# A change to a kernel

A Trainium2 kernel in raw Bass. Each change is traced through the code before it is run; then its result is given, and at the end why.

## The inputs

From the reference program:

~~~python
D_MODEL = 1024
BATCH = 1
SEQ = 512
DEPTH = 1
N_META = 16
BLOCK_Q = 128
A_HEADS = 8
A_HEAD_DIM = 64
A_WIDTH = A_HEADS * A_HEAD_DIM
IDX_HEADS = 8
IDX_DIM = 64
TOPK_MAX = 256
B_HEADS = 8
B_NOPE = 64
B_ROPE = 32
B_V = 64
B_WIDTH = B_HEADS * B_V
Q_LORA = 256
KV_LORA = 128
ROPE_THETA = 10000.0
REL_BUCKETS = 32
REL_MAX_DIST = 128
D_MIX = A_WIDTH + B_WIDTH
IN_SPLITS = (
    A_WIDTH,
    A_WIDTH,
    A_WIDTH,
    A_WIDTH,
    IDX_HEADS * IDX_DIM,
    IDX_DIM,
    IDX_HEADS,
    Q_LORA,
    KV_LORA,
    B_ROPE,
    B_WIDTH,
)
D_IN = sum(IN_SPLITS)
IN_OFFSETS = tuple(int(v) for v in np.cumsum(IN_SPLITS)[:-1])
ALPHA = (2.0 * DEPTH) ** 0.25
BETA = (8.0 * DEPTH) ** -0.25
LN_EPS = 1e-5
RMS_EPS = 1e-6
NEG = float(np.finfo(np.float32).min)
kernel_name = "hymba_dsa_mla_deepnorm"
_drawn_inputs = setup_inputs
def setup_inputs(seed: int = 0) -> dict:
    key = jax.random.key(seed)
    ks = jax.random.split(key, 16)
    f32 = jnp.float32
    nrm = lambda k, shape: jax.random.normal(k, shape, dtype=f32)
    return {
        "x": nrm(ks[0], (BATCH, SEQ, D_MODEL)),
        "meta_tokens": nrm(ks[1], (N_META, D_MODEL)),
        "ln_emb_g": 1.0 + 0.02 * nrm(ks[2], (D_MODEL,)),
        "ln_emb_b": 0.02 * nrm(ks[3], (D_MODEL,)),
        "w_in": nrm(ks[4], (DEPTH, D_MODEL, D_IN)) * D_MODEL ** -0.5,
        "w_uq": nrm(ks[5], (DEPTH, Q_LORA, B_HEADS * (B_NOPE + B_ROPE))) * Q_LORA ** -0.5,
        "q_norm_g": 1.0 + 0.02 * nrm(ks[6], (DEPTH, Q_LORA)),
        "w_ukv": nrm(ks[7], (DEPTH, KV_LORA, B_HEADS * (B_NOPE + B_V))) * KV_LORA ** -0.5,
        "kv_norm_g": 1.0 + 0.02 * nrm(ks[8], (DEPTH, KV_LORA)),
        "rel_bias": 0.2 * nrm(ks[9], (REL_BUCKETS, A_HEADS)),
        "w_out": nrm(ks[10], (DEPTH, D_MIX, D_MODEL)) * (D_MIX ** -0.5) * BETA,
        "ln_post_g": 1.0 + 0.02 * nrm(ks[11], (DEPTH, D_MODEL)),
        "ln_post_b": 0.02 * nrm(ks[12], (DEPTH, D_MODEL)),
    }
def setup_inputs(seed=0):
    import zlib
    import numpy as np
    out = dict(_drawn_inputs(seed))
    spreads = {}
    factors = {'ln_emb_g': 2.732,
     'ln_emb_b': 2.824,
     'q_norm_g': 8.0,
     'kv_norm_g': 8.0,
     'rel_bias': 8.0,
     'ln_post_g': 2.829,
     'ln_post_b': 2.887}
    for name, (base, spread) in spreads.items():
        noise = np.random.default_rng([zlib.crc32(name.encode()), seed]).standard_normal(out[name].shape)
        drawn = base * np.exp(spread * noise) if base else spread * noise
        out[name] = __import__('jax').numpy.asarray(drawn.astype(out[name].dtype))
    for name, factor in factors.items():
        out[name] = (out[name] * factor).astype(out[name].dtype)
    return out
~~~

## The kernel

This version passes the check below. Parts that the changes do not touch are left out, as marked.

~~~python
import math
from contextlib import ExitStack
import concourse.bass as bass
import concourse.mybir as mybir
import numpy as np
F32 = mybir.dt.float32
F32R = mybir.dt.float32r
BF16 = mybir.dt.bfloat16
ALU = mybir.AluOpType
ACT = mybir.ActivationFunctionType
AX_X = mybir.AxisListType.X
P = 128
D = 1024
DC = D // P
META = 16
NQ = 512
T = META + NQ
QT = NQ // P
TILES = [(4, META), (0, P), (1, P), (2, P), (3, P)]
HEADS = 8
HD = 64
PAIRS = HEADS // 2
ROPE = 32
QL = 256
KVL = 128
TOPK = 128
PICKED = TOPK - META
ROUNDS = PICKED // 8
SWAP = [*range(16, 32), *range(16)]
BUCKETS = 32
ALPHA = 2.0 ** 0.25
LN_EPS = 1e-5
RMS_EPS = 1e-6
SCALE_A = HD ** -0.5
SCALE_B = (HD + ROPE) ** -0.5
SCALE_W = HEADS ** -0.5
MASKED = float(2.0 ** 100)
FUTURE = -1e38
TAKEN = -3.4e38
QA, KA, VA, GA, QI, KI, WI, CQ, CKV, KPE, GB = 0, 512, 1024, 1536, 2048, 2560, 2624, 2632, 2888, 3016, 3048
CHUNKS = [(128 * j, min(128, T - 128 * j)) for j in range(5)]
KEYS = [r if j < QT else 2 * r for j, (t0, r) in enumerate(CHUNKS)]
NK = [META + 128 * (i + 1) for i in range(QT)]
POFF = [0, 144, 416, 816]
PW = 1344
SOFF = [800, 0, 1024, 272]
UNITS = [[3, 1, 0], [2]]
CO = [0, 512, 912, 1184, 1328]
IOFF = [896, 1024, 512, 0]
IW = 1280
VECW = 656
RING = 4
RAW = 3
BLOCKS = [("cq", 0), ("cq", 1), ("ckv", 0), ("kk", 0), ("qi", 0), ("qi", 1), ("gate", 0), ("gate", 1), ("qi", 2),
# ... lines 55 to 59 left out
EXTRA = [("out", 4), ("out", 5)]
NB = {b: n for n, b in enumerate(BLOCKS)}
UPQ = [(("uv", 0), 4), (("uqk", 2), 0), (("uqk", 2), 2), (("uqk", 2), 4)]
UPK = [(("uv", 0), 6), (("uv", 0), 7), (("uqk", 2), 6), (("uqk", 2), 7)]
SLOT, PREV = [], []
# ... lines 65 to 70 left out
    SLOT.append(_pos % RING)
    PREV.append(_owner.get(_pos % RING))
    _owner[_pos % RING] = len(SLOT) - 1
    _pos += 1
LOW_BY_DVE = [b in (("out", 0), ("out", 2), ("out", 4)) for b in BLOCKS]
FIRST_BLOCKS = 2
DIRECT = (0,)
HIGH_AT = [sum(2 if n in DIRECT else 1 for n in range(u + 1)) for u in range(DC)]
def last_reader(b):
    kind, n = BLOCKS[b]
    return {"ckv": ("ckv", 0, 1), "kk": ("kk", 0, 1),
            "uqpe": ("qpe", 1, 0), "uv": ("kn", 1, 1), "uqk": ("kn", 3, 1), "va": ("va", n // 2, 4),
            "ka": ("ka", n, 1), "out": ("out", n, 3)}.get(kind, (kind, n, 0))
def schedule():
    order, loaded = [], [0]
    def need(block, extra=0):
        while loaded[0] < len(BLOCKS) and (loaded[0] <= NB[block] or extra):
            prev = PREV[loaded[0]]
            if (prev is not None and ("J",) + last_reader(prev) not in order
                    or BLOCKS[loaded[0]] in EXTRA and ("S", 2 * HEADS - 1) not in order):
                assert loaded[0] > NB[block], (block, BLOCKS[prev])
                break
            extra -= loaded[0] > NB[block]
            order.append(("W", loaded[0]))
            loaded[0] += 1
    def job(kind, n=0, m=0, extra=1):
        block = {"cq": ("cq", 1), "ckv": ("ckv", 0), "kk": ("kk", 0), "qpe": ("uqpe", 0), "uv": ("uv", 0),
                 "qn": UPQ[n % PAIRS][0], "kn": UPK[n % PAIRS][0], "va": ("va", 2 * n + 1)}.get(kind, (kind, n))
        need(block)
        order.append(("J", kind, n, m))
        need(block, extra)
# ... lines 102 to 121 left out
    def pick(count):
        for _ in range(min(count, len(halves))):
            order.append(("TOPK", *halves.pop(0)))
# ... lines 125 to 218 left out
    for half in range(2):
# ... lines 220 to 236 left out
ORDER = schedule()
JOBS = [s[1:] for s in ORDER if s[0] == "J"]
NJ = {j: n for n, j in enumerate(JOBS)}
LAST_PIECES = [(0, 448), (448, 832), (832, D)]
TAIL = min(n for n, j in enumerate(JOBS) if j[0] == "out" and j[1] >= 4)
FRONT = range(NJ["uv", 0, 0], NJ["va", 0, 0] + 1)
def bank_of(j):
    if j in FRONT:
        n = (0, 2, 3, 1)[(j - FRONT[0]) % 4]
        return n if n >= 2 else (FRONT[0] + n) % 2
    if j >= TAIL:
        n = (j - TAIL) % 4
        return n if n >= 2 else (TAIL + n) % 2
    return j % 2
BANK = [bank_of(j) for j in range(len(JOBS))]
PRIOR = [max([i for i in range(j) if BANK[i] == BANK[j]], default=None) for j in range(len(JOBS))]
EMPTY = {"cq": (1, 0), "ckv": (1, 0), "kk": (4, 2), "qi": (1, 1), "gate": (1, 0), "qpe": (0, 2), "uv": (1, 0),
         "qn": (1, 1), "kn": (1, 1), "va": (1, 0), "qa": (2, 2), "ka": (4, 4), "out": (0, 1), "tq": (2, 0)}
BY_ACT, BY_DVE = [0], [0]
# ... lines 256 to 258 left out
BLOCK_OF = {"cq": lambda n, m: [("cq", 0), ("cq", 1)], "ckv": lambda n, m: [("ckv", 0)],
# ... lines 260 to 262 left out
MIXED = [s[1] for s in ORDER if s[0] == "MIX"]
LAST_JOB = [NJ[last_reader(_b)] for _b in range(len(BLOCKS))]
LAST_IN_JOB = max(n for n, j in enumerate(JOBS) if j[0] not in ("out", "tq"))
DROP_ROUNDS = (P - PICKED) // 8
TOPK_HALF = [lambda r: (3,), lambda r: (0, 1, 2) if r < DROP_ROUNDS else (1, 2)]
def topk_count(r, half):
    return 2 * sum(len(TOPK_HALF[half](n)) for n in range(r))
def build(nc, x, meta, ln_emb_g, ln_emb_b, rel_bias, ln_post_g, ln_post_b, weights, gains, onehot, cos_t,
          sin_t, out):
    vec_dram = nc.dram_tensor("bias_vector", (HEADS, VECW), F32, kind="Internal").ap()
    bias_dram = nc.dram_tensor("bias_by_distance", (HEADS, P, VECW), F32, kind="Internal").ap()
    ctx = ExitStack()
    with ctx:
        def sb(name, shape, dt=F32, into=None):
            return (into or ctx).enter_context(nc.sbuf_tensor(name, shape, dt))
        def sem(name):
            return ctx.enter_context(nc.semaphore(name))
        res = sb("res", [P, QT, D])
        hh = sb("hh", [P, DC, T], F32R)
        hl = sb("hl", [P, DC, T], F32R)
        raw = sb("raw", [P, RAW, DC, P])
        wh = sb("wh", [P, DC, RING * P], F32R)
# ... lines 285 to 305 left out
        mv = sb("mv", [P, 5, 2])
        rstd = sb("rstd", [P, 5])
# ... lines 308 to 313 left out
        gcol, bcol = gain[:, 0:DC], gain[:, DC:2 * DC]
# ... lines 315 to 334 left out
        bias = sb("bias", [P, 4, T], into=sparse)
# ... lines 336 to 352 left out
        ps_s = ctx.enter_context(nc.psum_tensor("ps_s", [P, 1536], F32))
        ps_t = ctx.enter_context(nc.psum_tensor("ps_t", [P, 1024], F32))
        ps_o = ctx.enter_context(nc.psum_tensor("ps_o", [P, 512], F32))
        ps_j = ctx.enter_context(nc.psum_tensor("ps_j", [P, 2, 512], F32))
        x_in = [sem(f"x_in{t}") for t in range(5)]
        par_in = sem("par_in")
# ... lines 359 to 361 left out
        raw_in = [sem(f"raw_in{s}") for s in range(RAW)]
# ... lines 363 to 368 left out
        made = sem("made")
        w_low = sem("w_low")
        w_low_dve = sem("w_low_dve")
        w_high = sem("w_high")
        w_high_dve = sem("w_high_dve")
        w_high_pool = sem("w_high_pool")
        xn_dve = sem("xn_dve")
        xn_act = sem("xn_act")
        first_in = [sem(f"first_in{b}") for b in range(FIRST_BLOCKS)]
        scaled = sem("scaled")
        res_done = sem("res_done")
        zeroed = sem("zeroed")
        stats = sem("stats")
        root = sem("root")
        xn_done = sem("xn_done")
        x_t = sem("x_t")
        h_aff = sem("h_aff")
        h_aff_act = sem("h_aff_act")
        h_high = sem("h_high")
# ... lines 388 to 392 left out
        meta_s = sem("meta_s")
# ... lines 394 to 398 left out
        vec_cp = sem("vec_cp")
# ... lines 400 to 437 left out
        def hbank(c):
            return (ps_s[:, 512:1024], ps_o[:, :], ps_t[:, 512:1024], ps_s[:, 1024:1536])[c % 4]
        def unit(u):
            i, a = u % 4, u // 4
            return (2 * i, 2 * i + 1), slice(META + 256 * a, META + 256 * a + 256)
        def ibank(h, u):
            w = (512, 512, 256)[u]
            if h % 2 == 0:
                return ps_s[:, 512 * u:512 * u + w]
            return ps_o[:, 0:w] if u == 2 else ps_t[:, 512 * u:512 * u + w]
        def job_bank(j):
            if BANK[j] >= 2:
                return ps_t[:, 512 * BANK[j] - 1024:512 * BANK[j] - 512]
            return ps_j[:, BANK[j], :]
        def vec_bank(n):
            return (ps_s[0:HEADS, 0:512], ps_t[0:HEADS, P:P + VECW - 512])[n]
        def mixed(low_, c):
            if c < 4:
                return (hl if low_ else hh)[:, c, 0:NQ]
            return (mbl if low_ else mbh)[:, c - 4, :]
        def cells(buf, b):
            kind = BLOCKS[b][0]
            rows = 4 if kind == "uqpe" else DC
            cols = {"kk": HD + ROPE + HEADS}.get(kind, P)
            return buf[:, 0:rows, 0:cols]
        def raw_of(b):
            return cells(raw[:, b % RAW, :, :], b)
        def ring_of(high, b):
            buf, slot = (wh if high else wl), SLOT[b]
            if slot >= RING:
                buf, slot = (wxh if high else wxl), slot - RING
            return cells(buf[:, :, slot * P:slot * P + P], b)
        def low_made(eng, b):
            eng.wait_ge(w_low, max(LOW_BY_DVE[:b + 1].count(False), FIRST_BLOCKS) + 4 - FIRST_BLOCKS)
            if any(LOW_BY_DVE[:b + 1]):
                eng.wait_ge(w_low_dve, LOW_BY_DVE[:b + 1].count(True))
        def slot_free(eng, b):
            if PREV[b] is not None:
                eng.wait_ge(job_mm, LAST_JOB[PREV[b]] + 1)
            if SLOT[b] >= RING:
                eng.wait_ge(s_min, 8 * HEADS)
        def high_made(eng, b):
            eng.wait_ge(w_high, b + 1 - FIRST_BLOCKS)
        def low_part(eng, b, done):
            high_made(eng, b)
            slot_free(eng, b)
            eng.tensor_tensor(ring_of(False, b), raw_of(b), ring_of(True, b).bitcast(F32),
                              ALU.subtract).then_inc(done, 1)
        def high_part(act, b):
            act.wait_ge(raw_in[b % RAW], 16 * (b // RAW + 1))
            slot_free(act, b)
            act.activation(ring_of(True, b), raw_of(b), ACT.Copy).then_inc(w_high, 1)
        def q_free(act, kind, n):
            if kind == "qi" and n >= 2:
                act.wait_ge(i_mm, 3 * (n - 1))
            if kind == "qa":
                act.wait_ge(i_mm, 3 * PAIRS)
                if n >= 2:
                    act.wait_ge(s_mm, 2 * (HEADS + 2 * n - 2))
        def k_free(act, n):
            if n:
                act.wait_ge(s_mm, 2 * (HEADS + 2 * n))
            else:
                act.wait_ge(s_mm, 2 * HEADS)
                act.wait_ge(job_mm, NJ["kn", PAIRS - 1, 1] + 1)
                act.wait_ge(rope_t, 2)
                act.wait_ge(low_dve, 3)
                act.wait_ge(kp, 5)
                act.wait_ge(qpe_in, 32 * PAIRS)
        block = ctx.enter_context(nc.Block())
        @block.sync
        def _(sp):
            sp.dma_start(x_meta, meta).then_inc(x_in[4], 16)
            def tile_in(t):
                sp.dma_start(res[:, t, :], x[0, t * P:(t + 1) * P, :]).then_inc(x_in[t], 16)
            tile_in(0)
            tile_in(1)
            sp.dma_start(gain[:, :], gains).then_inc(par_in, 16)
            sp.dma_start(rb[:, :], rel_bias).then_inc(par_in, 16)
            sp.dma_start(oh_sb, onehot).then_inc(oh_in, 16)
            tile_in(2)
            for half in range(2):
                c = slice(4 * half, 4 * half + 4)
                for b in range(FIRST_BLOCKS):
                    sp.dma_start(raw[:, b, c, :], weights[b, :, c, :]).then_inc(raw_in[b] if half else first_in[b], 16)
            tile_in(3)
            for b in range(FIRST_BLOCKS, len(BLOCKS)):
                if b >= RAW:
                    low_made(sp, b - RAW)
                sp.dma_start(raw_of(b), cells(weights[b], b)).then_inc(raw_in[b % RAW], 16)
                if b == 5:
                    sp.dma_start(cos_sb[:, :], cos_t).then_inc(tab_in, 16)
                    sp.dma_start(sin_sb[:, :], sin_t).then_inc(tab_in, 16)
                if b == 3:
                    sp.wait_ge(x_t, 1)
                    sp.dma_start(emb_g, ln_emb_g.partition_broadcast(P)).then_inc(emb_in, 16)
                    sp.dma_start(emb_b, ln_emb_b.partition_broadcast(P)).then_inc(emb_in, 16)
# ... lines 535 to 537 left out
            for t in range(QT - 1):
                sp.wait_ge(y_pool, t + 1)
                sp.dma_start(out[0, t * P:(t + 1) * P, :], res[:, t, :]).then_inc(y_out, 16)
            for n in (0, 2):
                a, b = LAST_PIECES[n]
                sp.wait_ge(y_done, n + 1)
                sp.dma_start(out[0, NQ - P:NQ, a:b], res[:, QT - 1, a:b]).then_inc(y_out, 16)
            sp.wait_ge(y_out, 16 * (QT + 2))
        @block.gpsimd
        def _(pool):
# ... lines 548 to 560 left out
            pool.affine_select(out=ci[:, NQ - P:NQ], in_=ci[:, NQ - P:NQ], compare_op=ALU.is_ge, fill=FUTURE,
                               base=0, pattern=[[-1, P]], channel_multiplier=1).then_inc(made, 1)
            for i in range(QT):
                last = mask[:, POFF[i] + NK[i] - 144:POFF[i] + NK[i]]
                pool.affine_select(out=last, in_=last, compare_op=ALU.is_ge, fill=MASKED, base=META,
                                   pattern=[[-1, 144]], channel_multiplier=1).then_inc(made, 1)
            def first_high(n):
                pool.wait_ge(raw_in[0] if n else first_in[0], 16)
                c = slice(4 * n, 4 * n + 4)
                pool.tensor_copy(wh[:, c, 0:P], raw[:, 0, c, :]).then_inc(w_high_pool, 1)
            first_high(0)
            first_high(1)
            for n in range(4):
                c = slice(2 * n, 2 * n + 2)
                pool.wait_ge(w_high_pool, n // 2 + 1)
                pool.wait_ge(w_high_dve, n // 2 + 1)
                pool.tensor_tensor(wl[:, c, 0:2 * P].rearrange("p c (b n) -> p b c n", b=2), raw[:, 0:2, c, :],
                                   wh[:, c, 0:2 * P].rearrange("p c (b n) -> p b c n", b=2).bitcast(F32),
                                   ALU.subtract).then_inc(w_low, 1)
            for stage, *arg in ORDER:
                if stage == "W":
                    if arg[0] > 1 and not LOW_BY_DVE[arg[0]]:
                        low_part(pool, arg[0], w_low)
                elif stage == "RES":
                    t = arg[0] // 2
                    pool.wait_ge(emb_in, 32)
                    pool.wait_ge(x_t, DC + 1)
                    if arg[0] % 2 == 0:
                        pool.tensor_tensor(res[:, t, :], res[:, t, :], emb_g, ALU.mult).then_inc(res_done, 1)
                    else:
                        pool.wait_ge(res_done, 2 * t + 1)
                        pool.tensor_tensor(res[:, t, :], res[:, t, :], emb_b, ALU.add).then_inc(res_done, 1)
                elif stage == "KPE":
                    k0, k1 = k_b[HD:HD + ROPE, 0, :], k_b[HD:HD + ROPE, 1, :]
# ... lines 595 to 597 left out
                    pool.wait_ge(tab_in, 32)
                    pool.tensor_tensor(k1, k1, cos_sb[HD:HD + ROPE, :], ALU.mult).then_inc(kp, 1)
                    pool.tensor_tensor(k0, k0, sin_sb[HD:HD + ROPE, :], ALU.mult).then_inc(kp, 1)
                    pool.wait_ge(kp, 3)
                    pool.tensor_tensor(k0, k0, k1, ALU.add).then_inc(kp, 1)
                    pool.wait_ge(kp, 4)
                    pool.tensor_copy(k1, k0).then_inc(kp, 1)
# ... lines 605 to 637 left out
                elif stage == "LNC" and arg[0] == QT - 2:
# ... lines 639 to 641 left out
                    pool.wait_ge(xn_done, t + 1)
                    pool.tensor_tensor(y, y, post_b, ALU.add).then_inc(y_pool, 1)
                elif stage == "LNC" and arg[0] < QT - 1:
                    t = arg[0]
                    y = res[:, t, :]
                    pool.wait_ge(post_in, 32)
                    pool.wait_ge(xn_done, t + 1)
                    pool.tensor_tensor(y, y, post_g, ALU.mult).then_inc(ln_pool, 1)
                    pool.wait_ge(ln_pool, t + 1)
                    pool.tensor_tensor(y, y, post_b, ALU.add).then_inc(y_pool, 1)
        @block.scalar
        def _(act):
            def spread_bias(h):
                src = bass.AP(bias_dram.tensor, h * P * VECW, [[VECW - 1, P], [1, T]])
                if h >= 4:
                    act.wait_ge(folded, QT * (h - 3))
                act.dma_start(bias[:, h % 4, :], src).then_inc(bias_in[h], 16)
            def deviation(n):
                t, r = TILES[n]
                act.wait_ge(stats, n + 1)
                act.activation(rstd[0:r, t:t + 1], mv[0:r, t, 1:2], ACT.Sqrt, bias=eps_ln[0:r, 0:1]).then_inc(root, 1)
            def normal(n, need):
                t, r = TILES[n]
                src = x_meta if t == 4 else res[:, t, :]
                act.wait_ge(shift, need)
                act.activation(src, src, ACT.Identity, bias=nmr[0:r, t:t + 1],
                               scale=rstd[0:r, t:t + 1]).then_inc(xn_act, 1)
            def high(u):
                chunks, s = unit(u)
                act.wait_ge(x_t, u + 2)
                for n, c in enumerate(chunks):
                    half = hbank(u)[:, 256 * n:256 * n + 256]
                    if u in DIRECT:
                        act.activation(hh[:, c, s], half, ACT.Identity, bias=bcol[:, c:c + 1],
                                       scale=gcol[:, c:c + 1]).then_inc(h_high, 1)
                    else:
                        act.activation(half, half, ACT.Identity, bias=bcol[:, c:c + 1],
                                       scale=gcol[:, c:c + 1]).then_inc(h_aff_act, 1)
                if u not in DIRECT:
                    act.wait_ge(h_aff_act, 2 * sum(n not in DIRECT for n in range(u + 1)))
                    act.activation(hh[:, chunks[0]:chunks[1] + 1, s], hbank(u).rearrange("p (c n) -> p c n", c=2),
                                   ACT.Copy).then_inc(h_high, 1)
            deviation(0)
            normal(0, 2)
            deviation(1)
            normal(1, 4)
            deviation(2)
            act.wait_ge(par_in, 32)
            high(0)
            deviation(3)
            high(1)
            high(2)
            deviation(4)
            high(3)
            high(4)
            high_part(act, 2)
            high(5)
            high(6)
            high(7)
            for stage, *arg in ORDER:
                if stage == "W":
                    if arg[0] >= 3:
                        high_part(act, arg[0])
                elif stage == "J":
# ... lines 706 to 710 left out
                    if kind == "cq":
                        act.activation(cq_t[:, n, :], bank, ACT.Copy).then_inc(job_act, 1)
                        act.wait_ge(job_act, BY_ACT[j + 1])
                        act.activation(cqh[:, n, :], cq_t[:, n, :], ACT.Square).then_inc(sq_high, 1)
                    elif kind == "ckv":
                        s = slice(264 * m, 264 * m + 264)
                        act.activation(ckv_t[:, s], bank[:, 0:264], ACT.Copy).then_inc(job_act, 1)
                        act.wait_ge(job_act, BY_ACT[j + 1])
                        act.activation(ckh[:, s], ckv_t[:, s], ACT.Square).then_inc(sq_high, 1)
                    elif kind == "kk":
                        for v in range(2):
                            act.activation(ki[HD * v:HD * v + HD, 0, 264 * m:264 * m + 264], bank[0:HD, 0:264],
                                           ACT.Copy).then_inc(job_act, 1)
                        act.activation(k_b[HD:HD + ROPE, 1, 264 * m:264 * m + 264], bank[HD:HD + ROPE, 0:264],
                                       ACT.Copy).then_inc(job_act, 1)
                        a, b = (META, 0) if m == 0 else (0, 264 - META)
                        act.activation(wit[:, b:b + 264 - a], bank[HD + ROPE:HD + ROPE + HEADS, a:264],
                                       ACT.Copy).then_inc(job_act, 1)
                    elif kind == "qi":
                        q_free(act, kind, n)
# ... lines 731 to 763 left out
                    elif kind == "tq":
                        k = n % 2
                        act.activation(pt[:, k, CO[2] + META:CO[2] + META + 256], bank[:, 0:256],
                                       ACT.Copy).then_inc(job_act, 1)
                        act.activation(pt[:, k, CO[3] + META:CO[3] + META + P], bank[:, 256:384],
                                       ACT.Copy).then_inc(job_act, 1)
                    elif kind == "ka":
                        k_free(act, n)
                        for e in range(2):
                            for v in range(2):
                                act.activation(ks[HD * v:HD * v + HD, e, v, 264 * m:264 * m + 264],
                                               bank[HD * e:HD * e + HD, 0:264], ACT.Copy).then_inc(job_act, 1)
                elif stage == "QPE":
                    n = arg[0]
# ... lines 778 to 789 left out
                    act.wait_ge(kp, 5)
                    act.wait_ge(qpe_in, 32 * PAIRS)
                    for h in range(3):
                        spread_bias(h)
                elif stage == "VEC":
                    act.wait_ge(vec_mm, 2)
                    for n in range(2):
                        w = (512, VECW - 512)[n]
                        act.activation(vec_sb[:, 512 * n:512 * n + w], vec_bank(n), ACT.Copy, scale=-1.0).then_inc(vec_cp, 1)
                    act.wait_ge(vec_cp, 2)
                    act.dma_start(vec_dram, vec_sb).then_inc(vec_out, 16)
                elif stage == "SS" and arg[0] == 0:
                    act.wait_ge(ss_mm, 1)
                    act.activation(rq, ps_s[:, 0:NQ], ACT.Sqrt, bias=eps_rms[:, 0:1], scale=1.0 / QL).then_inc(root, 1)
                elif stage == "SS":
                    act.wait_ge(ss_mm, 2)
                    for m in range(2):
                        act.activation(rkv[:, 264 * m:264 * m + 264], ps_s[:, 512 + 512 * m:776 + 512 * m], ACT.Sqrt,
                                       bias=eps_rms[:, 0:1], scale=1.0 / KVL).then_inc(root, 1)
                elif stage == "CAST" and arg[0] == 0:
                    for c in range(2):
                        act.wait_ge(normed, c + 1)
                        act.activation(cqh[:, c, :], cq_t[:, c, :], ACT.Copy).then_inc(low_act, 1)
                elif stage == "CAST":
                    act.wait_ge(normed, 3)
                    act.activation(ckh[:, :], ckv_t, ACT.Copy).then_inc(low_act, 1)
                elif stage == "WI":
                    act.wait_ge(wi_mm, 1)
                    act.activation(wi[:, :, :], ps_o[:, 0:QT * HEADS].rearrange("p (t h) -> p t h", t=QT),
                                   ACT.Copy, scale=SCALE_W).then_inc(wi_cp, 1)
                elif stage == "I":
                    h = arg[0]
# ... lines 822 to 854 left out
                elif stage == "LNB":
# ... lines 856 to 862 left out
                    if t == QT - 2:
                        act.wait_ge(centred, 2)
                        act.wait_ge(shift, 7 + 2 * t + 1)
                        y = res[:, t, :]
                        act.activation(y, y, ACT.Identity, scale=rstd[:, t:t + 1]).then_inc(xn_done, 1)
                    elif t < QT - 2:
                        act.wait_ge(shift, 7 + 2 * t + 2)
                        y = res[:, t, :]
                        act.activation(y, y, ACT.Identity, bias=nmr[:, t:t + 1], scale=rstd[:, t:t + 1]).then_inc(xn_done, 1)
        @block.vector
        def _(dve):
            dve.memset(eps_ln[:, :], LN_EPS).then_inc(eps, 1)
            dve.memset(eps_rms[:, :], RMS_EPS).then_inc(eps, 1)
            dve.wait_ge(eps, 2)
            def stat(n, half):
                t, r = TILES[n]
                src = x_meta if t == 4 else res[:, t, :]
                if half == 0:
                    dve.wait_ge(x_in[t], 16)
                dve.bn_stats(st[0:r, t, half, :], src[0:r, 512 * half:512 * half + 512]).then_inc(bn_s, 1)
                if half == 1:
                    dve.wait_ge(bn_s, 2 * n + 2)
                    dve.bn_aggr(mv[0:r, t, :], st[0:r, t, :, :].rearrange("p a b -> p (a b)")).then_inc(stats, 1)
            def inverse(n, done):
                t, r = TILES[n]
                dve.wait_ge(root, n + 1)
                dve.reciprocal(rstd[0:r, t:t + 1], rstd[0:r, t:t + 1]).then_inc(shift, 1)
                dve.wait_ge(shift, done)
                if n < 2:
                    dve.scalar_tensor_tensor(out=nmr[0:r, t:t + 1], in0=mv[0:r, t, 0:1], scalar=-1.0,
                                             in1=rstd[0:r, t:t + 1], op0=ALU.mult, op1=ALU.mult).then_inc(shift, 1)
                else:
                    dve.tensor_scalar(res[:, t, :], res[:, t, :], mv[:, t, 0:1], rstd[:, t:t + 1], ALU.subtract,
                                      ALU.mult).then_inc(xn_dve, 1)
            def first_high(n):
                dve.wait_ge(raw_in[1] if n else first_in[1], 16)
                c = slice(4 * n, 4 * n + 4)
                dve.tensor_copy(wh[:, c, P:2 * P], raw[:, 1, c, :]).then_inc(w_high_dve, 1)
            def low(u):
                chunks, s = unit(u)
                dve.wait_ge(h_high, HIGH_AT[u])
                if u in DIRECT:
                    for n, c in enumerate(chunks):
                        half = hbank(u)[:, 256 * n:256 * n + 256]
                        dve.tensor_scalar(half, half, gcol[:, c:c + 1], bcol[:, c:c + 1], ALU.mult,
                                          ALU.add).then_inc(h_aff, 1)
                    dve.wait_ge(h_aff, 2 * sum(n in DIRECT for n in range(u + 1)))
                c = slice(chunks[0], chunks[1] + 1)
                dve.tensor_tensor(hl[:, c, s], hbank(u).rearrange("p (c n) -> p c n", c=2), hh[:, c, s].bitcast(F32),
                                  ALU.subtract).then_inc(h_low, 1)
            stat(0, 0)
            stat(0, 1)
            stat(1, 0)
            inverse(0, 1)
            stat(1, 1)
            stat(2, 0)
            inverse(1, 3)
            stat(2, 1)
            stat(3, 0)
            inverse(2, 5)
            first_high(0)
            stat(3, 1)
            first_high(1)
            dve.wait_ge(par_in, 32)
            low(0)
            stat(4, 0)
            stat(4, 1)
            inverse(3, 6)
            low(1)
            inverse(4, 7)
            low(2)
            low(3)
            mt = iw[:, 1024:1024 + P].rearrange("p (c n) -> p c n", c=DC)
            pm = ps_t[:, 0:P].rearrange("p (c n) -> p c n", c=DC)
            dve.wait_ge(x_t, 1)
            dve.tensor_tensor(mt, pm, gcol[:, :].unsqueeze(2).broadcast_to((P, DC, META)), ALU.mult).then_inc(meta_s, 1)
            dve.wait_ge(meta_s, 1)
            dve.tensor_tensor(mt, mt, bcol[:, :].unsqueeze(2).broadcast_to((P, DC, META)), ALU.add).then_inc(meta_s, 1)
            dve.wait_ge(meta_s, 2)
            dve.tensor_copy(hh[:, :, 0:META], mt).then_inc(meta_s, 1)
            dve.wait_ge(meta_s, 3)
            dve.tensor_tensor(hl[:, :, 0:META], mt, hh[:, :, 0:META].bitcast(F32), ALU.subtract).then_inc(meta_s, 1)
            for u in range(4, DC):
                low(u)
            for buf, x, count in ((hh, 0, h_high), (hl, META, h_low)):
                dve.wait_ge(count, HIGH_AT[-1] if x == 0 else DC)
                dve.tensor_copy(ht[:, :, x:x + META], buf[:, :, T - META:T]).then_inc(tails, 1)
            for stage, *arg in ORDER:
                if stage == "W":
                    if LOW_BY_DVE[arg[0]]:
                        low_part(dve, arg[0], w_low_dve)
                elif stage == "J":
# ... lines 955 to 959 left out
                    if kind == "cq":
                        dve.wait_ge(job_act, BY_ACT[j + 1])
                        dve.tensor_tensor(cq_sq[:, n, :], cq_t[:, n, :], cq_t[:, n, :], ALU.mult).then_inc(squared, 1)
                        dve.wait_ge(squared, 2 * n + 1)
                        dve.wait_ge(sq_high, n + 1)
                        dve.tensor_tensor(cql[:, n, :], cq_sq[:, n, :], cqh[:, n, :].bitcast(F32),
                                          ALU.subtract).then_inc(squared, 1)
                    elif kind == "ckv":
                        s = slice(264 * m, 264 * m + 264)
                        dve.wait_ge(job_act, BY_ACT[j + 1])
                        dve.tensor_tensor(ckv_sq[:, s], ckv_t[:, s], ckv_t[:, s], ALU.mult).then_inc(squared, 1)
                        dve.wait_ge(squared, 4 + 2 * m + 1)
                        dve.wait_ge(sq_high, 2 + m + 1)
                        dve.tensor_tensor(ckl[:, s], ckv_sq[:, s], ckh[:, s].bitcast(F32),
                                          ALU.subtract).then_inc(squared, 1)
                    elif kind == "kk":
                        dve.wait_ge(job_act, BY_ACT[j] + 2)
# ... lines 977 to 1190 left out
                elif stage == "LNB":
# ... lines 1192 to 1206 left out
                    for a, b in LAST_PIECES:
                        y = res[:, t, a:b]
                        dve.scalar_tensor_tensor(out=y, in0=y, scalar=rstd[:, t:t + 1], in1=post_b[:, a:b],
                                                 op0=ALU.mult, op1=ALU.add).then_inc(y_done, 1)
        @block.tensor
        def _(pe):
            def busy(count):
                for _ in range(count):
                    pe.transpose(ps_j[:, 1, 0:P], ident[:, :], ident[:, :])
# ... lines 1216 to 1218 left out
            for c in range(DC):
                last = pe.transpose(ps_t[:, c * META:(c + 1) * META], x_meta[:, c * P:(c + 1) * P],
                                    ident[0:META, 0:META])
            last.then_inc(x_t, 1)
            pe.wait_ge(oh_in, 16)
            pe.wait_ge(par_in, 32)
            for n, (a, b) in enumerate([(0, 512), (512, VECW)]):
                pe.matmul(vec_bank(n), rb[:, :], oh_sb[:, a:b], start=True, stop=True).then_inc(vec_mm, 1)
            def spread(u):
                chunks, s = unit(u)
                if u >= 4:
                    pe.wait_ge(h_low, u - 3)
                for n, c in enumerate(chunks):
                    for k in range(2):
                        a = 256 * n + P * k
                        last = pe.transpose(hbank(u)[:, a:a + P], res[:, 2 * (u // 4) + k, c * P:(c + 1) * P], ident[:, :])
                last.then_inc(x_t, 1)
            def high(u):
                chunks, s = unit(u)
                a = 256 * (u // 4)
                pe.wait_ge(w_high_pool, u % 4 // 2 + 1)
                pe.wait_ge(w_high_dve, u % 4 // 2 + 1)
                for n, c in enumerate(chunks):
                    pe.wait_ge(h_high, HIGH_AT[u] - int(u in DIRECT and n == 0))
                    for k in range(2):
                        pe.matmul(ps_j[:, k, a:a + 256], wh[:, c, k * P:k * P + P], hh[:, c, s], start=c == 0, stop=False,
                                  skip_group_check=True)
                pe.wait_ge(w_low, u % 4 + 1)
                for c in chunks:
                    for k in range(2):
                        pe.matmul(ps_j[:, k, a:a + 256], wl[:, c, k * P:k * P + P], hh[:, c, s], start=False, stop=False,
                                  skip_group_check=True)
            def low(u):
                chunks, s = unit(u)
                a = 256 * (u // 4)
                pe.wait_ge(h_low, u + 1)
                for k in range(2):
                    for c in chunks:
                        last = pe.matmul(ps_j[:, k, a:a + 256], wh[:, c, k * P:k * P + P], hl[:, c, s], start=False,
                                         stop=c == DC - 1, skip_group_check=True)
                    if u == DC - 1:
                        last.then_inc(job_mm, 1)
            pe.wait_ge(xn_act, 2)
            pe.wait_ge(xn_dve, 1)
            spread(0)
            spread(1)
            spread(2)
            spread(3)
            high(0)
            high(1)
            low(0)
            high(2)
            low(1)
            high(3)
            pe.wait_ge(xn_dve, 3)
            spread(4)
            low(2)
            low(3)
            spread(5)
            high(4)
            spread(6)
            high(5)
            low(4)
            spread(7)
            high(6)
            low(5)
            high(7)
            low(6)
            low(7)
            pe.wait_ge(meta_s, 4)
            def passes(dst, weights, states, rows, flip=False, ready=None, part=(True, True)):
                (wa, wb), (ha, hb) = weights, states
                n, count = 0, 3 * len(rows)
                for r in rows:
                    if ready:
                        ready(r)
                    for w, h in ((wa, ha), (wa, hb), (wb, ha)):
                        a, b = (h(r), w(r)) if flip else (w(r), h(r))
                        last = pe.matmul(dst, a, b, start=n == 0 and part[0], stop=n == count - 1 and part[1])
                        n += 1
                return last
            def both(high, low_, f):
                return (lambda r: f(high, r)), (lambda r: f(low_, r))
            def output_part(n, m, start, end):
                high, low_, s = wh, wl, SLOT[NB["out", n]] * P
                if s >= RING * P:
                    high, low_, s = wxh, wxl, s - RING * P
                base = 4 if n < 4 else 0
                def ready(i):
                    pe.wait_ge(mix_h, MIXED.index(base + i) + 1)
                    pe.wait_ge(mix_l, MIXED.index(base + i) + 1 + int(base == 0 and i >= 2))
                dst = job_bank(NJ["out", n, m])[:, 0:256].rearrange("p (a n) -> p a n", a=2)
                return passes(dst, both(high, low_, lambda x, i: x[:, 2 * i:2 * i + 2, s:s + P]),
                              both(False, True, lambda x, i: mixed(x, base + i)[:, m * P:m * P + P]), range(start, end),
                              flip=True, ready=ready if n in (0, 4, 5) and m == 0 else None, part=(start == 0, end == 4))
            def bank_free(j):
                if PRIOR[j] is None and BANK[j] >= 2:
                    pe.wait_ge(i_add, 4 * HEADS)
                elif BANK[j] >= 2 and j >= TAIL > PRIOR[j]:
                    pe.wait_ge(t_act, 2 * HEADS)
                    pe.wait_ge(t_dve, 2 * HEADS)
                elif PRIOR[j] is not None:
                    pe.wait_ge(job_act, BY_ACT[PRIOR[j] + 1])
                    if BY_DVE[PRIOR[j] + 1]:
                        pe.wait_ge(job_dve, BY_DVE[PRIOR[j] + 1])
# ... lines 1324 to 1551 left out
def tables():
    half = BUCKETS // 2
    k = np.arange(VECW)
    dist = np.maximum(np.where(k <= T, NK[-1] - P - k, NK[-1] - P + VECW - k), 0)
    far = half + (np.log(np.maximum(dist, 1).astype(np.float32) / np.float32(half))
                  / np.float32(math.log(128 / half)) * np.float32(BUCKETS - half)).astype(np.int32)
    bucket = np.where(dist < half, dist, np.minimum(far, BUCKETS - 1))
    onehot = (np.arange(BUCKETS)[:, None] == bucket[None, :]).astype(np.float32)
    freq = np.float32(10000.0) ** (-np.arange(0, ROPE, 2, dtype=np.float32) / np.float32(ROPE))
    ang = np.arange(T, dtype=np.float32)[None, :] * freq.astype(np.float32)[:, None]
    cos, sin = np.cos(ang), np.sin(ang)
    return onehot, np.tile(np.concatenate([cos, cos]), (4, 1)), np.tile(np.concatenate([-sin, sin]), (4, 1))
NAMES = ["x", "meta_tokens", "ln_emb_g", "ln_emb_b", "rel_bias", "ln_post_g", "ln_post_b"]
def kernel(**inputs):
# ... lines 1566 to 1575 left out
    args = [nc.dram_tensor(n, a.shape, mybir.dt.from_np(a.dtype), kind="ExternalInput").ap()
            for n, a in arrays.items()]
    out = nc.dram_tensor("out", (1, NQ, D), F32, kind="ExternalOutput").ap()
# ... lines 1579 to 1582 left out
~~~

## The check

Each version is built for the chip and then run in the instruction-level simulator with its race detector on. The run must end, and the outputs must be finite and agree with the reference within bounds. A version can fail by a data race, a semaphore race, a deadlock, NaN or inf, wrong values, a read of memory that it has not written, or a refusal by the build. The simulator fills memory that was never written with NaN and refuses most reads of bytes that still belong to an earlier tile.

## Change 1, to the kernel above

~~~diff
--- before.py
+++ after.py
@@ -74,8 +74,7 @@
     _pos += 1
 LOW_BY_DVE = [b in (("out", 0), ("out", 2), ("out", 4)) for b in BLOCKS]
 FIRST_BLOCKS = 2
-DIRECT = (0,)
-HIGH_AT = [sum(2 if n in DIRECT else 1 for n in range(u + 1)) for u in range(DC)]
+GAIN_BY_DVE = [u in (1, 5, 7) for u in range(DC)]
 def last_reader(b):
     kind, n = BLOCKS[b]
     return {"ckv": ("ckv", 0, 1), "kk": ("kk", 0, 1),
@@ -372,6 +371,7 @@
         w_high = sem("w_high")
         w_high_dve = sem("w_high_dve")
         w_high_pool = sem("w_high_pool")
+        w_first_act = sem("w_first_act")
         xn_dve = sem("xn_dve")
         xn_act = sem("xn_act")
         first_in = [sem(f"first_in{b}") for b in range(FIRST_BLOCKS)]
@@ -477,7 +477,10 @@
             if SLOT[b] >= RING:
                 eng.wait_ge(s_min, 8 * HEADS)
         def high_made(eng, b):
-            eng.wait_ge(w_high, b + 1 - FIRST_BLOCKS)
+            if b == FIRST_BLOCKS:
+                eng.wait_ge(w_high_pool, 3)
+            else:
+                eng.wait_ge(w_high, b - FIRST_BLOCKS)
         def low_part(eng, b, done):
             high_made(eng, b)
             slot_free(eng, b)
@@ -520,7 +523,8 @@
                 c = slice(4 * half, 4 * half + 4)
                 for b in range(FIRST_BLOCKS):
                     sp.dma_start(raw[:, b, c, :], weights[b, :, c, :]).then_inc(raw_in[b] if half else first_in[b], 16)
-            tile_in(3)
+                if half == 0:
+                    tile_in(3)
             for b in range(FIRST_BLOCKS, len(BLOCKS)):
                 if b >= RAW:
                     low_made(sp, b - RAW)
@@ -564,19 +568,23 @@
                 last = mask[:, POFF[i] + NK[i] - 144:POFF[i] + NK[i]]
                 pool.affine_select(out=last, in_=last, compare_op=ALU.is_ge, fill=MASKED, base=META,
                                    pattern=[[-1, 144]], channel_multiplier=1).then_inc(made, 1)
-            def first_high(n):
-                pool.wait_ge(raw_in[0] if n else first_in[0], 16)
-                c = slice(4 * n, 4 * n + 4)
-                pool.tensor_copy(wh[:, c, 0:P], raw[:, 0, c, :]).then_inc(w_high_pool, 1)
-            first_high(0)
-            first_high(1)
-            for n in range(4):
+            def first_low(n):
                 c = slice(2 * n, 2 * n + 2)
-                pool.wait_ge(w_high_pool, n // 2 + 1)
-                pool.wait_ge(w_high_dve, n // 2 + 1)
                 pool.tensor_tensor(wl[:, c, 0:2 * P].rearrange("p c (b n) -> p b c n", b=2), raw[:, 0:2, c, :],
                                    wh[:, c, 0:2 * P].rearrange("p c (b n) -> p b c n", b=2).bitcast(F32),
                                    ALU.subtract).then_inc(w_low, 1)
+            pool.wait_ge(w_first_act, 1)
+            pool.wait_ge(w_high_dve, 1)
+            first_low(0)
+            first_low(1)
+            for b in range(FIRST_BLOCKS):
+                pool.wait_ge(raw_in[b], 16)
+                pool.tensor_copy(wh[:, 4:8, b * P:b * P + P], raw[:, b, 4:8, :]).then_inc(w_high_pool, 1)
+            pool.wait_ge(w_high_pool, 2)
+            first_low(2)
+            first_low(3)
+            pool.wait_ge(raw_in[2], 16)
+            pool.tensor_copy(ring_of(True, 2), raw_of(2)).then_inc(w_high_pool, 1)
             for stage, *arg in ORDER:
                 if stage == "W":
                     if arg[0] > 1 and not LOW_BY_DVE[arg[0]]:
@@ -666,36 +674,41 @@
                 act.wait_ge(shift, need)
                 act.activation(src, src, ACT.Identity, bias=nmr[0:r, t:t + 1],
                                scale=rstd[0:r, t:t + 1]).then_inc(xn_act, 1)
+            def gains_of(u):
+                act.wait_ge(x_t, u + 2)
+                for n, c in enumerate(unit(u)[0]):
+                    half = hbank(u)[:, 256 * n:256 * n + 256]
+                    act.activation(half, half, ACT.Identity, bias=bcol[:, c:c + 1],
+                                   scale=gcol[:, c:c + 1]).then_inc(h_aff_act, 1)
             def high(u):
                 chunks, s = unit(u)
-                act.wait_ge(x_t, u + 2)
-                for n, c in enumerate(chunks):
-                    half = hbank(u)[:, 256 * n:256 * n + 256]
-                    if u in DIRECT:
-                        act.activation(hh[:, c, s], half, ACT.Identity, bias=bcol[:, c:c + 1],
-                                       scale=gcol[:, c:c + 1]).then_inc(h_high, 1)
-                    else:
-                        act.activation(half, half, ACT.Identity, bias=bcol[:, c:c + 1],
-                                       scale=gcol[:, c:c + 1]).then_inc(h_aff_act, 1)
-                if u not in DIRECT:
-                    act.wait_ge(h_aff_act, 2 * sum(n not in DIRECT for n in range(u + 1)))
-                    act.activation(hh[:, chunks[0]:chunks[1] + 1, s], hbank(u).rearrange("p (c n) -> p c n", c=2),
-                                   ACT.Copy).then_inc(h_high, 1)
+                if GAIN_BY_DVE[u]:
+                    act.wait_ge(h_aff, 2 * GAIN_BY_DVE[:u + 1].count(True))
+                else:
+                    act.wait_ge(h_aff_act, 2 * GAIN_BY_DVE[:u + 1].count(False))
+                act.activation(hh[:, chunks[0]:chunks[1] + 1, s], hbank(u).rearrange("p (c n) -> p c n", c=2),
+                               ACT.Copy).then_inc(h_high, 1)
             deviation(0)
             normal(0, 2)
             deviation(1)
             normal(1, 4)
             deviation(2)
+            act.wait_ge(first_in[0], 16)
+            act.activation(wh[:, 0:4, 0:P], raw[:, 0, 0:4, :], ACT.Copy).then_inc(w_first_act, 1)
             act.wait_ge(par_in, 32)
+            gains_of(0)
             high(0)
+            high(1)
             deviation(3)
-            high(1)
+            gains_of(2)
             high(2)
+            gains_of(3)
             deviation(4)
             high(3)
+            gains_of(4)
             high(4)
-            high_part(act, 2)
             high(5)
+            gains_of(6)
             high(6)
             high(7)
             for stage, *arg in ORDER:
@@ -892,21 +905,19 @@
                     dve.scalar_tensor_tensor(out=nmr[0:r, t:t + 1], in0=mv[0:r, t, 0:1], scalar=-1.0,
                                              in1=rstd[0:r, t:t + 1], op0=ALU.mult, op1=ALU.mult).then_inc(shift, 1)
                 else:
-                    dve.tensor_scalar(res[:, t, :], res[:, t, :], mv[:, t, 0:1], rstd[:, t:t + 1], ALU.subtract,
-                                      ALU.mult).then_inc(xn_dve, 1)
-            def first_high(n):
-                dve.wait_ge(raw_in[1] if n else first_in[1], 16)
-                c = slice(4 * n, 4 * n + 4)
-                dve.tensor_copy(wh[:, c, P:2 * P], raw[:, 1, c, :]).then_inc(w_high_dve, 1)
+                    for x in (0, 512):
+                        part = res[:, t, x:x + 512]
+                        dve.tensor_scalar(part, part, mv[:, t, 0:1], rstd[:, t:t + 1], ALU.subtract,
+                                          ALU.mult).then_inc(xn_dve, 1)
+            def gains_of(u):
+                dve.wait_ge(x_t, u + 2)
+                for n, c in enumerate(unit(u)[0]):
+                    half = hbank(u)[:, 256 * n:256 * n + 256]
+                    dve.tensor_scalar(half, half, gcol[:, c:c + 1], bcol[:, c:c + 1], ALU.mult,
+                                      ALU.add).then_inc(h_aff, 1)
             def low(u):
                 chunks, s = unit(u)
-                dve.wait_ge(h_high, HIGH_AT[u])
-                if u in DIRECT:
-                    for n, c in enumerate(chunks):
-                        half = hbank(u)[:, 256 * n:256 * n + 256]
-                        dve.tensor_scalar(half, half, gcol[:, c:c + 1], bcol[:, c:c + 1], ALU.mult,
-                                          ALU.add).then_inc(h_aff, 1)
-                    dve.wait_ge(h_aff, 2 * sum(n in DIRECT for n in range(u + 1)))
+                dve.wait_ge(h_high, u + 1)
                 c = slice(chunks[0], chunks[1] + 1)
                 dve.tensor_tensor(hl[:, c, s], hbank(u).rearrange("p (c n) -> p c n", c=2), hh[:, c, s].bitcast(F32),
                                   ALU.subtract).then_inc(h_low, 1)
@@ -920,18 +931,25 @@
             stat(2, 1)
             stat(3, 0)
             inverse(2, 5)
-            first_high(0)
+            dve.wait_ge(first_in[1], 16)
+            dve.tensor_copy(wh[:, 0:4, P:2 * P], raw[:, 1, 0:4, :]).then_inc(w_high_dve, 1)
+            dve.wait_ge(par_in, 32)
+            gains_of(1)
             stat(3, 1)
-            first_high(1)
-            dve.wait_ge(par_in, 32)
             low(0)
+            low(1)
             stat(4, 0)
             stat(4, 1)
             inverse(3, 6)
-            low(1)
+            low(2)
             inverse(4, 7)
-            low(2)
             low(3)
+            gains_of(5)
+            low(4)
+            gains_of(7)
+            low(5)
+            low(6)
+            low(7)
             mt = iw[:, 1024:1024 + P].rearrange("p (c n) -> p c n", c=DC)
             pm = ps_t[:, 0:P].rearrange("p (c n) -> p c n", c=DC)
             dve.wait_ge(x_t, 1)
@@ -942,10 +960,8 @@
             dve.tensor_copy(hh[:, :, 0:META], mt).then_inc(meta_s, 1)
             dve.wait_ge(meta_s, 3)
             dve.tensor_tensor(hl[:, :, 0:META], mt, hh[:, :, 0:META].bitcast(F32), ALU.subtract).then_inc(meta_s, 1)
-            for u in range(4, DC):
-                low(u)
             for buf, x, count in ((hh, 0, h_high), (hl, META, h_low)):
-                dve.wait_ge(count, HIGH_AT[-1] if x == 0 else DC)
+                dve.wait_ge(count, DC)
                 dve.tensor_copy(ht[:, :, x:x + META], buf[:, :, T - META:T]).then_inc(tails, 1)
             for stage, *arg in ORDER:
                 if stage == "W":
@@ -1236,10 +1252,13 @@
             def high(u):
                 chunks, s = unit(u)
                 a = 256 * (u // 4)
-                pe.wait_ge(w_high_pool, u % 4 // 2 + 1)
-                pe.wait_ge(w_high_dve, u % 4 // 2 + 1)
-                for n, c in enumerate(chunks):
-                    pe.wait_ge(h_high, HIGH_AT[u] - int(u in DIRECT and n == 0))
+                if u % 4 < 2:
+                    pe.wait_ge(w_first_act, 1)
+                    pe.wait_ge(w_high_dve, 1)
+                else:
+                    pe.wait_ge(w_high_pool, 2)
+                pe.wait_ge(h_high, u + 1)
+                for c in chunks:
                     for k in range(2):
                         pe.matmul(ps_j[:, k, a:a + 256], wh[:, c, k * P:k * P + P], hh[:, c, s], start=c == 0, stop=False,
                                   skip_group_check=True)
@@ -1262,28 +1281,29 @@
             pe.wait_ge(xn_dve, 1)
             spread(0)
             spread(1)
+            pe.wait_ge(xn_dve, 2)
             spread(2)
             spread(3)
             high(0)
             high(1)
             low(0)
+            low(1)
             high(2)
-            low(1)
             high(3)
-            pe.wait_ge(xn_dve, 3)
+            low(2)
+            pe.wait_ge(xn_dve, 6)
             spread(4)
-            low(2)
+            spread(5)
             low(3)
-            spread(5)
+            spread(6)
             high(4)
-            spread(6)
+            spread(7)
+            low(4)
             high(5)
-            low(4)
-            spread(7)
+            low(5)
             high(6)
-            low(5)
+            low(6)
             high(7)
-            low(6)
             low(7)
             pe.wait_ge(meta_s, 4)
             def passes(dst, weights, states, rows, flip=False, ready=None, part=(True, True)):
~~~

### Trace

1. Hunks in order.
- `DIRECT`, `HIGH_AT` removed; `GAIN_BY_DVE` is true for u = 1, 5, 7.
- New semaphore `w_first_act`.
- `high_made`: block 2 waits `w_high_pool >= 3`, later blocks `w_high >= b - 2`.
- SP: `tile_in(3)` moves between the weight halves.
- Pool: copies chunks 4:8 of `wh` for blocks 0, 1, and all of block 2; `first_low` writes `wl`.
- ACT: `gains_of` in place on `hbank(u)`; `high` is one Copy; new copy `wh[:, 0:4, 0:P]`; `high_part(act, 2)` removed.
- DVE: `inverse` for n >= 2 in two 512-column halves (`xn_dve` twice); `gains_of`; `low` waits `h_high >= u+1`.
- DVE order: `low(4..7)` move ahead of the meta block that reads `pm = ps_t[:, 0:P]`; the tails wait `DC`.
- PE: new weight waits in `high`; `xn_dve` 2 and 6; order of `spread`/`high`/`low` changed.

2. `w_high`. ACT's loop runs `high_part` only for `arg[0] >= 3`, so block 3 gives count 1 and block b gives b-2. This matches the new wait. Block 2 is the third `w_high_pool` increment.

3. Is `w_high_pool` ambiguous? Values waited: 2 and 3. The third increment is issued behind `pool.wait_ge(w_high_pool, 2)`, so 2 can only mean both chunk-4:8 copies. No wait on 1 is printed any more.

4. First weights. `first_low(0)`, `(1)` read chunks 0:4 of `raw[:, 0:2]` and `wh[:, :, 0:256]`. ACT writes block 0's part after `first_in[0] >= 16`, DVE block 1's after `first_in[1] >= 16`; Pool waits `w_first_act >= 1` and `w_high_dve >= 1`. `first_low(2)`, `(3)` follow `raw_in[0]`, `raw_in[1]` and `w_high_pool >= 2`. `w_low` still gets four increments before the loop, as `+ 4 - FIRST_BLOCKS` in `low_made` assumes. PE `high(u)` with u%4 < 2 reads chunks 0..3, otherwise 4..7; each branch waits on the right writers.

5. Pool's block-2 copy drops `slot_free`. For `PREV[2]` None and slot 2 that function waits on nothing; the lines that fill `SLOT`/`PREV` are partly left out. `raw` slot 2 is reloaded for b = 5 after `low_made(sp, 2)`, and that `low_part` waits `w_high_pool >= 3`. PE's wait before using block 2 is left out.

6. `xn_dve`: `inverse(2)` is tile 1 (counts 1, 2), `inverse(3)` tile 2 (3, 4), `inverse(4)` tile 3 (5, 6). `spread(0)`, `(1)` read chunks 0..3, columns 0..511 of tiles 0 and 1: count 1 is the x = 0 half. `spread(2)`, `(3)` follow count 2; `spread(4..7)` follow 6. `shift` and `root` counts are untouched: `deviation(0..4)` keep their order.

7. Gain counts. `h_aff` from DVE: u = 1, 5, 7 give 2, 4, 6; `high(1)`, `(5)`, `(7)` wait 2·1, 2·2, 2·3. `h_aff_act`: u = 0, 2, 3, 4, 6 give 2, 4, 6, 8, 10, equal to `2 * count(False)`. `h_high` rises once per `high(u)` in order 0..7, ending at 8 = `DC`. Each in-place gain has one fp32 PSUM tensor input and SBUF pointer scalars behind `par_in >= 32`, which is legal on both engines. Per bank the chain is spread → gains → `high` → `low` → `spread(u+4)` (`h_low >= u+1`), with every link a semaphore.

8. Deadlock? DVE `gains_of(1)` needs `x_t >= 3`, which is `spread(1)`, needing `xn_act >= 2`, `xn_dve >= 1`, both earlier. ACT `high(1)` follows it. `low(0)`, `low(1)` follow. `inverse(3)` needs `deviation(3)` (`stats >= 4`, from `stat(3,1)`). `inverse(4,7)` needs `deviation(4)`, issued after `gains_of(3)`, needing `stats >= 5`; met. `low(3)` needs `high(3)`. PE reaches `xn_dve >= 6` needing, of the `h_low` counts, only `h_low >= 3`. `gains_of(5)` needs `spread(5)` (`h_low >= 2`). `gains_of(7)` needs `x_t >= 9`: PE passes `spread(6)`, `high(4)` (`h_high >= 5`), then `spread(7)` (`h_low >= 4`). ACT `high(5)`, `gains_of(6)`, `high(6)`, `high(7)` then complete. SP's tile 3 load and its weight loads of blocks 0, 1 and 2 have no waits. No cycle appears.

9. Accumulation in `ps_j`. `start=c == 0` fires in `high(0)` and `high(4)`. The Trainium skill, PSUM — Partial Sum Buffer, states that such a matmul clears the written-bits of the whole bank. Columns 0:256 must be finished before `high(4)`: `low(0..3)` and `high(0..3)` all precede it in PE order, and that page gives matmuls in program order. `stop` at c = 7 lands in `low(3)` and `low(7)`. The sums are intact.

10. The meta block now reads bank 0 of `ps_t` after `low(7)`. Who else touches that bank? PE writes `ps_t[:, 0:128]` (x_t = 1), then `vec_bank(1)` at columns 128:272. The first `dve.wait_ge(x_t, u+2)` orders the read behind both. PE's job section starts at `pe.wait_ge(meta_s, 4)`, so `job_bank` with `BANK` 2 and `ibank` come after the read. PE `low(7)` needs `h_low >= 8`, raised before the meta block, and `meta_s` then reaches 4.

11. ACT's "VEC" stage reads `vec_bank(1)`, bank 0 of `ps_t`, partitions 0:8, after `vec_mm >= 2` only. Is it ordered with DVE's `pm` read? Before the change, ACT's `high(7)` waited `x_t >= 9`, so `spread(7)`, so `h_low >= 4`, which is `low(3)`. The meta block came after `low(3)`, so that chain did not cover it. A longer one might: none of `spread(4..7)` waits beyond `h_low >= 4`, and the ACT loop could begin without `meta_s`. The printed waits thus left the pair unordered before as well as now. Both accesses are reads of disjoint columns, though the Trainium skill, PSUM — Partial Sum Buffer, counts two engines reading one bank × quadrant together as a collision. A "J" stage ahead of "VEC" waits on PE: `job_mm` for jobs 0, 1 rises in `low(7)`, ahead of `meta_s >= 4`; later jobs follow it. The position of "VEC" in `ORDER` is left out, so no finding is drawn. The same holds for `vec_bank(0)`, bank 0 of `ps_s`, which no `hbank` uses.

12. `mt` in `iw[:, 1024:1152]` is written later than before. Aliases such as `x_meta`, `emb_g` are defined in left-out lines. `hh[:, :, 0:META]` is disjoint from ACT's slices from column 16 on. The tails copy waits `h_high`, `h_low >= 8`. Pool's "RES" stage waits `x_t >= 9`, after the last read of `res` by `spread(7)`.

13. Engines. ACT already writes float32r `wh` by Copy in `high_part`, Pool by `tensor_copy`; the new operands are 128-partition SBUF slices of matching shape, [128,4,128] and [128,8,128]. No buffer grows; one semaphore is added.

14. Weighing. No certain fault shows in the printed lines. The riskiest new access is DVE's in-place write `gains_of(1)` to `ps_o`, closed by `dve.wait_ge(x_t, u + 2)` before it and `act.wait_ge(h_aff, ...)` after it. The remaining exposure lies in left-out lines: PE's wait for block 2, any other `xn_dve` or `w_high` wait, and "VEC" against the later meta read, each a possible race. The forecast is a pass.

Verdict before the run: it passes the check (chance of passing: 77 in 100).

### Result

The version failed with a data race.

~~~text
PsumBankConflict: PSUM bank conflict (core 0): Activation READ(ps_t) and the earlier DVE READ(ps_t) both use PSUM bank 3, partitions 0-31, and nothing orders them: the earlier instruction is DVE instruction #46 and engine Activation is only synchronized with DVE instructions through #45.
Prior Instruction I-1406 : DVE TensorTensor wait:S[x_t]>=1 out=[dt.float32@iw_set+1024:[[1280, 128], [1, 128]]] in=[dt.float32@ps_t_set:[[1024, 128], [1, 128]], dt.float32@gain_set:[[19, 128], [1, 8], [0, 16]]] op=AluOpType.mult  update:S[meta_s]++1
Current Instruction I-654 : ACT Activation out=[dt.float32@mix_set+512:[[4096, 8], [1, 144]]] in=[dt.float32@ps_t_set+128:[[1024, 8], [1, 144]], 0, -1, 0] func=ActivationFunctionType.Copy  update:S[vec_cp]++1
~~~

## Trying a fix

Step 11 found this pair: ACT I-654 is "VEC" reading `vec_bank(1)`, and DVE I-1406, #46, is the first `pm` read. By count, #45 is `low(7)`. "VEC" can wait for #46's own increment, `meta_s` 1, which keeps the new DVE order.

~~~diff
--- before.py
+++ after.py
@@ -807,4 +807,5 @@
                 elif stage == "VEC":
                     act.wait_ge(vec_mm, 2)
+                    act.wait_ge(meta_s, 1)
                     for n in range(2):
                         w = (512, VECW - 512)[n]
~~~

I-1406 raises `meta_s` to 1, so the wait orders its bank read before both "VEC" copies. Later increments follow the counted one through DVE's own waits, so the count is safe. No cycle arises: the meta block needs `h_high` up to 8, which ACT raises before its `ORDER` loop. `vec_bank(0)` is in another bank. What remains is a hidden conflict in left-out lines or aliases of `iw`; a pass is likely. Chance of passing: 85 in 100.

The patched version passed the check.

The pass confirms that the wait on `meta_s` orders the two bank reads and that nothing else in the changed order fails this check; the patched version was not run on a chip. It cures the fault and keeps the change whole. It also holds the `vec_bank(0)` copy behind the `pm` read, though only `vec_bank(1)` shares the bank of that read: by the printed lines the wait could stand before that copy alone, which was not run.

## Why change 1 failed

The deciding rule is the Trainium skill's, PSUM — Partial Sum Buffer: two engines must not use one bank × quadrant at the same time, even for two reads of disjoint columns.

In the passing kernel the meta block stood before DVE's `low(4)`. PE ran `low(4)`, which waits `h_low >= 5`, before `spread(7)`, and ACT's `high(7)` waited `x_t >= 9`, so ACT was behind the `pm` read. The change moves DVE's `low(4..7)` ahead of the meta block, so no `h_low` count covers that read any more. Whether a job behind `meta_s >= 4` still orders "VEC" turns on its place in `ORDER`, which is left out; the message settles that: ACT is synchronized with DVE only through #45, `low(7)`, and the read is #46.

On a chip, that page says an overlap raises `PSUM_COLLISION` and can corrupt the reads; whether the two overlap in time there was not run.

The trace in hindsight. Step 11 named the right pair and the right rule, then drew no finding: it noted that the position of "VEC" in `ORDER` is left out, and it held that "The printed waits thus left the pair unordered before as well as now." That is false of the time before. It counted only the waits inside the `spread` calls (at most `h_low >= 4`) and ignored the waits PE passes earlier in its queue. The old PE order has `low(4)` directly before `spread(7)`, and that `low(4)` waits `h_low >= 5`, raised by DVE after the meta block.

So printed lines ordered the pair in the passing kernel wherever "VEC" sits in `ORDER`, and the loss of that chain should have been a finding. Step 14 then ranked `gains_of(1)` on `ps_o` as the riskiest access and listed "VEC" against the meta read only as remaining exposure. The patched version passed with that one pair ordered. Steps 7 and 9, on the gain counts and the sums in `ps_j`, hold.

To carry over. When a PSUM access changes place against other instructions in its engine's stream, trace the chain that ordered it against every other engine's access to the same bank × quadrant, reads included, counting all waits an intermediate engine passes before its signal, and check that this chain, or another, still orders the pair.
